# A change to a kernel

A Trainium2 kernel in raw Bass for eight cores. Each change is traced through the code before it is run; then its result is given, and at the end why.

## The inputs

From the reference program:

~~~python
D_MODEL = 1024
BATCH = 8
SEQ = 4096
DEPTH = 1
HEAD_DIM = 64
N_ATTN_HEADS = 8
N_GMLP_GROUPS = 8
D_ATTN = N_ATTN_HEADS * HEAD_DIM
D_GMLP = N_GMLP_GROUPS * HEAD_DIM
D_MIX = D_ATTN + D_GMLP
D_IN = 3 * D_ATTN + 2 * D_GMLP
DILATIONS = ((128, 1), (512, 4), (2048, 16))
ROPE_THETA = 500000.0
ROPE_DIM = HEAD_DIM // 4
CHUNK = 128
D_FF = 2816
CONV_WIDTH = 3
D_PLE = 256
LN_EPS = 1e-5
ALPHA = (2.0 * DEPTH) ** 0.25
BETA = (8.0 * DEPTH) ** -0.25
NEG_INF = -1e30
def setup_inputs(seed: int = 0) -> dict:
    key = jax.random.key(seed)
    ks = jax.random.split(key, 24)
    nrm = lambda k, shape, scale: jax.random.normal(k, shape, dtype=jnp.float32) * scale
    gain = lambda k, n: 1.0 + nrm(k, (DEPTH, n), 0.01)
    bias = lambda k, n: nrm(k, (DEPTH, n), 0.01)
    x = nrm(ks[0], (BATCH, SEQ, D_MODEL), 1.0)
    p = nrm(ks[1], (DEPTH, BATCH, SEQ, D_PLE), 1.0)
    offs = jax.random.randint(ks[2], (BATCH, 1), 0, 1024, dtype=jnp.int32)
    positions = offs + jnp.arange(SEQ, dtype=jnp.int32)[None, :]
    w_in = nrm(ks[3], (DEPTH, D_MODEL, D_IN), D_MODEL ** -0.5)
    col_scale = jnp.concatenate([jnp.ones((2 * D_ATTN,), jnp.float32),
                                 jnp.full((D_ATTN,), BETA, jnp.float32),
                                 jnp.ones((2 * D_GMLP,), jnp.float32)])
    w_in = w_in * col_scale
    return {
        "x": x,
        "p": p,
        "positions": positions,
        "w_in": w_in,
        "ln_z_g": gain(ks[4], D_GMLP),
        "ln_z_b": bias(ks[5], D_GMLP),
        "w_s": nrm(ks[6], (DEPTH, N_GMLP_GROUPS, CHUNK, CHUNK), CHUNK ** -0.5),
        "b_s": 1.0 + nrm(ks[7], (DEPTH, N_GMLP_GROUPS, CHUNK), 0.01),
        "w_o": nrm(ks[8], (DEPTH, D_MIX, D_MODEL), BETA * D_MIX ** -0.5),
        "ln1_g": gain(ks[9], D_MODEL),
        "ln1_b": bias(ks[10], D_MODEL),
        "w_ff_a": nrm(ks[11], (DEPTH, D_MODEL, D_FF), BETA * D_MODEL ** -0.5),
        "w_ff_b": nrm(ks[12], (DEPTH, D_MODEL, D_FF), BETA * D_MODEL ** -0.5),
        "conv_w": nrm(ks[13], (DEPTH, CONV_WIDTH, D_FF), CONV_WIDTH ** -0.5),
        "conv_b": bias(ks[14], D_FF),
        "w_ff_down": nrm(ks[15], (DEPTH, D_FF, D_MODEL), BETA * D_FF ** -0.5),
        "ln2_g": gain(ks[16], D_MODEL),
        "ln2_b": bias(ks[17], D_MODEL),
        "w_ple_gate": nrm(ks[18], (DEPTH, D_MODEL, D_MODEL), D_MODEL ** -0.5),
        "b_ple_gate": bias(ks[19], D_MODEL),
        "w_ple_in": nrm(ks[20], (DEPTH, D_PLE, D_MODEL), BETA * D_PLE ** -0.5),
        "ln3_g": gain(ks[21], D_MODEL),
        "ln3_b": bias(ks[22], D_MODEL),
    }
~~~

## The kernel

This version passes the check below. Parts that the changes do not touch are left out, as marked.

~~~python
import numpy as np
import concourse.bass as bass
import concourse.mybir as mybir
from concourse.bass_utils import run_bass_kernel_spmd
F32 = mybir.dt.float32
BF16 = mybir.dt.bfloat16
I32 = mybir.dt.int32
AF = mybir.ActivationFunctionType
ALU = mybir.AluOpType
S = 4096
D = 1024
DFF = 2816
NF = 22
DPLE = 256
ALPHA = float(2.0 ** 0.25)
EPS = 1e-5
PI = float(np.pi)
TWO_PI = float(2 * np.pi)
C1 = 6.28125
C2 = TWO_PI - C1
KB = 1024
HT = 2048
NPT = 6
LOOK = 2
NR = 16
PREF = 6
NCHUNK = 84
NW = 8
NVB = 20
class Tick:
    def __init__(self, nc, name):
        self.sem = nc.alloc_semaphore(name)
        self.n = 0
    def up(self, ins):
        ins.then_inc(self.sem, 1)
        self.n += 1
        return self.n
def attention_groups():
    out = []
    acc = 0
    for w in range(8):
        n16 = w // 4
        for hh in range(2):
            tiles = []
            blk = []
            for b in range(4):
                n = 4 * w + b
                sl = slice(128 * n, 128 * (n + 1))
                blk.append((sl, sl, slice(128 * b, 128 * (b + 1)), ("VB1", n % 8), b))
            tiles.append((blk, 128, "L"))
            blk = []
            for b in range(4):
                n = 4 * w + b
                if n:
                    blk.append((slice(128 * (n - 1), 128 * n), slice(128 * n, 128 * (n + 1)),
                                slice(128 * b, 128 * (b + 1)), ("VB1", (n - 1) % 8), b))
            tiles.append((blk, 128, "U"))
            blk = []
            for r in range(4):
                sl = slice(512 * w + r, 512 * (w + 1), 4)
                blk.append((sl, sl, slice(r, 512, 4), ("VB4", (w % 2) * 4 + r), r))
            tiles.append((blk, 128, "L"))
            if w:
                blk = []
                for r in range(4):
                    blk.append((slice(512 * (w - 1) + r, 512 * w, 4), slice(512 * w + r, 512 * (w + 1), 4),
                                slice(r, 512, 4), ("VB4", ((w - 1) % 2) * 4 + r), r))
                tiles.append((blk, 128, "U"))
            blk = []
            for r in range(16):
                blk.append((slice(2048 * n16 + r, 2048 * (n16 + 1), 16), slice(512 * w + r, 512 * (w + 1), 16),
                            slice(r, 512, 16), ("VB16", n16 * 16 + r), r))
            tiles.append((blk, 32, "L"))
            if n16:
                blk = []
                for r in range(16):
                    blk.append((slice(r, 2048, 16), slice(512 * w + r, 512 * (w + 1), 16),
                                slice(r, 512, 16), ("VB16", r), r))
                tiles.append((blk, 32, "U"))
            for gi, (blk, n, kind) in enumerate(tiles):
                out.append(dict(blk=blk, n=n, kind=kind, w=w, hh=hh, po=64 * hh, acc=acc, lo=blk[0][4] * n,
                                hi=(blk[-1][4] + 1) * n, first=gi == 0, last=gi == len(tiles) - 1,
                                window=gi == 0 and hh == 0))
            acc += 1
    return out
def build():
    nc = bass.Bass("TRN2", target_bir_lowering=False)
    def din(name, shape, dt=F32):
        return nc.dram_tensor(name, list(shape), dt, kind="ExternalInput").ap()
    x_d = din("x", [S, D])
    p_d = din("p", [S, DPLE])
    pos_d = din("pos", [1, S], I32)
    w_in_d = din("w_in", [D, 2560])
    w_sw_d = din("w_sw", [D, 1024])
    lzg_d = din("ln_z_g", [1, 512])
    lzb_d = din("ln_z_b", [1, 512])
    wsT_d = din("w_sT", [8, 128, 128])
    bs_d = din("b_s", [8, 128])
    wo_d = din("w_o", [D, D])
    LNP = ("ln1_g", "ln1_b", "ln2_g", "ln2_b", "ln3_g", "ln3_b", "b_ple_gate")
    ln_d = {nm: din(nm, [1, D]) for nm in LNP}
    wa_d = din("w_ff_a", [D, DFF])
    wb_d = din("w_ff_b", [D, DFF])
    cw_d = din("cw", [128, 3 * NF])
    cb_d = din("cb", [128, NF])
    wd_d = din("w_ff_down", [DFF, D])
    wg_d = din("w_ple_gate", [D, D])
    wp_d = din("w_ple_in", [DPLE, D])
    ident_d = din("ident", [128, 128])
    mL_d = din("maskL", [128, 128])
    mU_d = din("maskU", [128, 128])
    ropec_d = din("ropec", [128, 2])
    lnT_d = din("lnT", [128, 32])
    out_d = nc.dram_tensor("out", [S, D], F32, kind="ExternalOutput").ap()
    tape = nc.dram_tensor("tape", [NCHUNK, 128, D], BF16).ap()
    chunks = []
    for k in range(8):
        chunks.append((wo_d[128 * k:128 * (k + 1), :], False))
    for f in range(NF):
        chunks.append((wa_d[:, 128 * f:128 * (f + 1)], True))
        chunks.append((wb_d[:, 128 * f:128 * (f + 1)], True))
    for f in range(NF):
        chunks.append((wd_d[128 * f:128 * (f + 1), :], False))
    for k in range(8):
        chunks.append((wg_d[128 * k:128 * (k + 1), :], False))
    for k in range(2):
        chunks.append((wp_d[128 * k:128 * (k + 1), :], False))
    def sb(name, shape, dt, off):
        assert off % 32 == 0, (name, off)
        return nc.alloc_sbuf_tensor_at(name, list(shape), dt, offset=int(off))
    ps = nc.alloc_psum_tensor("ps", [128, 8, 512], F32)
    psb = ps.bitcast(BF16)
    CC = sb("CC", [128, 8, S], BF16, 16 * KB)
    TC = sb("TC", [128, S], F32, 48 * KB)
    TS = sb("TS", [128, S], F32, 64 * KB)
    c0 = 80 * KB
    identf = sb("identf", [128, 128], F32, c0)
    identb = sb("identb", [128, 128], BF16, c0 + 512)
    mL = sb("mL", [128, 128], BF16, c0 + 768)
    mU = sb("mU", [128, 128], BF16, c0 + 1024)
    ropec = sb("ropec", [128, 2], F32, c0 + 1280)
    lnst = sb("lnst", [128, 4, 2, 6], F32, c0 + 1312)
    lnmv = sb("lnmv", [128, 4, 4], F32, c0 + 1312 + 192)
    epsb = sb("epsb", [128, 1], F32, c0 + 1600)
    e0 = 146 * KB
    pos_i = sb("pos_i", [128, HT], I32, e0)
    pos_f = sb("pos_f", [128, HT], F32, e0 + 8 * KB)
    ang = sb("ang", [128, HT], F32, e0 + 16 * KB)
    a2 = sb("a2", [128, HT], F32, e0 + 24 * KB)
    ki = sb("ki", [128, HT], I32, e0 + 32 * KB)
    rr = sb("rr", [128, HT], F32, e0 + 40 * KB)
    tt_ = sb("tt_", [128, HT], F32, e0 + 48 * KB)
    XT = sb("XT", [128, 8, S], BF16, 82 * KB)
    Qt = sb("Qt", [128, S], BF16, 146 * KB)
    Kt = sb("Kt", [128, S], BF16, 154 * KB)
    Vt = sb("Vt", [128, S], BF16, 162 * KB)
    wbuf = [sb("wbuf%d" % i, [128, 8, 128], BF16, 170 * KB + 2 * KB * i) for i in range(4)]
    t1 = [sb("t1_%d" % i, [128, 512], F32, 178 * KB + 4 * KB * i) for i in range(2)]
    t2 = [sb("t2_%d" % i, [128, 512], F32, 180 * KB + 4 * KB * i) for i in range(2)]
    xs = [sb("xs%d" % i, [128, D], BF16, 186 * KB + 2 * KB * i) for i in range(2)]
    PT = [sb("PT%d" % i, [128, 512], BF16, 190 * KB + KB * i) for i in range(NPT)]
    VB = {
        "VB1": sb("VB1", [128, 8, 3, 64], BF16, 196 * KB),
        "VB4": sb("VB4", [128, 8, 3, 64], BF16, 199 * KB),
        "VB16": sb("VB16", [128, 32, 3, 64], BF16, 202 * KB),
    }
    rc = [sb("rc%d" % i, [128, 512], F32, 214 * KB + 2 * KB * i) for i in range(2)]
    g0 = 146 * KB
    wz = sb("wz", [128, 8, 512], BF16, g0)
    wu = [sb("wu%d" % c, [128, 8, 128], BF16, g0 + 8 * KB + 2 * KB * c) for c in range(4)]
    wsf = sb("wsf", [128, 8, 128], F32, g0 + 16 * KB)
    wsm = sb("wsm", [128, 8, 128], BF16, g0 + 20 * KB)
    bsb = sb("bsb", [128, 4, 128], F32, g0 + 22 * KB)
    lzg = sb("lzg", [128, 512], F32, g0 + 24 * KB)
    lzb = sb("lzb", [128, 512], F32, g0 + 26 * KB)
    ug = [sb("ug%d" % i, [128, 4, 512], F32, g0 + 28 * KB + 8 * KB * i) for i in range(2)]
    mx = [sb("mx%d" % i, [128, 4, 128], F32, g0 + 50 * KB + 2 * KB * i) for i in range(2)]
    zg = [sb("zg%d" % i, [128, 512], F32, g0 + 54 * KB + 2 * KB * i) for i in range(4)]
    zn = [sb("zn%d" % i, [128, 512], BF16, g0 + 62 * KB + KB * i) for i in range(4)]
    t0 = 82 * KB
    lnp = {nm: sb("lnp_" + nm, [128, D], F32, t0 + 4 * KB * i) for i, nm in enumerate(LNP)}
    x1s = [sb("x1_%d" % i, [128, 4, D], F32, 110 * KB + 16 * KB * i) for i in range(2)]
    gT = sb("gT", [128, NF, 512], BF16, 142 * KB)
    pT = sb("pT", [128, 2, 512], BF16, 164 * KB)
    ring = [sb("ring%d" % i, [128, D], BF16, 166 * KB + 2 * KB * i) for i in range(NR)]
    xr = sb("xr0", [128, D], F32, 198 * KB)
    pbt = [sb("pbt%d" % i, [128, DPLE], BF16, 202 * KB + 512 * i) for i in range(4)]
    abuf = [sb("abuf%d" % i, [128, 520], F32, 204 * KB + 2080 * i) for i in range(2)]
    cacc = [sb("cacc%d" % i, [128, 512], F32, 209 * KB + 2 * KB * i) for i in range(2)]
    gtmp = [sb("gtmp%d" % i, [128, D], F32, 213 * KB + 4 * KB * i) for i in range(2)]
    cw = sb("cw", [128, 3 * NF], F32, 221 * KB)
    cb = sb("cb", [128, NF], F32, 221 * KB + 288)
    halo = sb("halo", [128, NF, 2], F32, 221 * KB + 384)
    lnT = sb("lnT", [128, 32], F32, 221 * KB + 576)
    G = attention_groups()
    NG = len(G)
    def sem(name):
        return nc.alloc_semaphore(name)
    s_idf, s_idb, s_mL, s_mU, s_ropec = (sem(n) for n in ("idf", "idb", "maskl", "masku", "ropec_in"))
    s_pos, s_posf, s_rr, s_sin = (sem(n) for n in ("pos_in", "pos_read", "rr_made", "sin_done"))
    s_ones = sem("vb_ones")
    s_xs = [sem("xs_in%d" % j) for j in range(2)]
    s_xtp, s_xta, s_xtd = (sem(n) for n in ("xt_transposed", "xt_by_act", "xt_by_dve"))
    s_wb = [sem("wbuf_in%d" % i) for i in range(4)]
    s_qk, s_t2, s_rope = (sem(n) for n in ("qk_projected", "rope_read", "rope_done"))
    s_v, s_vcp, s_vbt, s_vb = (sem(n) for n in ("v_projected", "v_copied", "vb_transposed", "vb_copied"))
    s_sc, s_exp, s_mkp, s_mkd, s_pv = (sem(n) for n in ("scored", "exped", "masked_pool", "masked_dve", "pv_done"))
    s_acc, s_rc, s_norm = (sem(n) for n in ("acc_done", "recip_done", "attn_done"))
    s_tape = [sem("tape%d" % i) for i in range(4)]
    s_gw = [sem("gmlp_w%d" % i) for i in range(5)]
    s_wsf, s_lzg, s_lzb, s_bs = (sem(n) for n in ("wsf_in", "lzg_in", "lzb_in", "bs_in"))
    s_wsm, s_u, s_ug, s_z, s_zg = (sem(n) for n in ("wsm_made", "u_projected", "u_gelu", "z_projected", "z_gelu"))
    s_zmv, s_zsd, s_znm, s_znrm, s_zn = (sem(n) for n in ("z_meanvar", "z_std", "z_scales", "z_normed", "z_affine"))
    s_sp, s_mx, s_cg = (sem(n) for n in ("spatial_done", "mixed", "gmlp_out"))
    s_lnp = [sem("lnp_in%d" % i) for i in range(7)]
    s_cw, s_cb, s_lnT, s_halo0, s_eps = (sem(n) for n in ("cw_in", "cb_in", "lnT_in", "halo_zero", "eps_set"))
    s_ring = [sem("ring_in%d" % i) for i in range(NR)]
    s_ruse = sem("ring_used")
    s_xr, s_wo, s_x1a = (sem(n) for n in ("xr_in", "wo_done", "x1_added"))
    s_mv, s_sd, s_nmr, s_nrm = (sem(n) for n in ("ln_meanvar", "ln_std", "ln_scales", "ln_normed"))
    s_tr, s_cta, s_ctd, s_aff = (sem(n) for n in ("ln_transposed", "ct_by_act", "ct_by_dve", "ln_affine"))
    s_pb = [sem("p_in%d" % i) for i in range(4)]
    s_pt, s_pT = (sem(n) for n in ("p_transposed", "p_copied"))
    s_a, s_b, s_ab, s_hal, s_h0, s_cc, s_c2, s_gl, s_gt = (sem(n) for n in (
        "a_done", "b_done", "a_copied", "halo_saved", "halo_put", "conv_tap2", "conv_taps", "gelu_done", "gated"))
    s_dn, s_x2, s_gp, s_gb, s_sg, s_gm, s_x3 = (sem(n) for n in (
        "down_done", "x2_added", "gate_done", "gate_biased", "gate_sigmoid", "gate_times", "x3_added"))
    s_out = [[sem("out%d_%d" % (i, tt)) for tt in range(4)] for i in range(2)]
    def act_tiles(i):
        return (i + 1) // 2
    def mask_ap(g):
        src = mL if g["kind"] == "L" else mU
        nb = (g["hi"] - g["lo"]) // g["n"]
        if g["n"] == 128:
            return src[:, :].unsqueeze(1).broadcast_to([128, nb, 128])
        wl = g["w"] % 4
        return src[:, 32 * wl:32 * (wl + 1)].unsqueeze(1).broadcast_to([128, nb, 32])
    def mask_op(eng, gq, g):
        pt = PT[gq % NPT][:, g["lo"]:g["hi"]].rearrange("p (a b) -> p a b", b=g["n"])
        return eng.tensor_tensor(out=pt, in0=pt, in1=mask_ap(g), op=ALU.mult)
    def vb_plan(hp):
        first = []
        for n16 in range(2):
            for r8 in range(2):
                first.append(("VB16", n16 * 16 + r8 * 8,
                              [slice(2048 * n16 + r8 * 8 + q, 2048 * (n16 + 1), 16) for q in range(8)]))
        per_w = []
        for w in range(8):
            per_w.append([
                ("VB1", (4 * w) % 8, [slice(128 * (4 * w + b), 128 * (4 * w + b + 1)) for b in range(4)]),
                ("VB4", (w % 2) * 4, [slice(512 * w + r, 512 * (w + 1), 4) for r in range(4)]),
            ])
        return first, per_w
    def ring_wait(pe, m):
        pe.wait_ge(s_ring[m % NR], 16 * (m // NR + 1))
    def pe_program(pe):
        pe.wait_ge(s_idb, 16)
        for i in range(32):
            j = i % 2
            pe.wait_ge(s_xs[j], 16 * (i // 2 + 1))
            if i >= 2:
                pe.wait_ge(s_xta if j == 0 else s_xtd, i // 2)
            for k in range(8):
                ins = pe.transpose(out=psb[:, 4 + j, k * 128:(k + 1) * 128], in_=xs[j][:, k * 128:(k + 1) * 128],
                                   identity=identb[:])
            ins.then_inc(s_xtp, 1)
        def proj(bank, slot, t8):
            for kc in range(8):
                ins = pe.matmul(ps[:, bank, :], lhsT=wbuf[slot][:, kc, :], rhs=XT[:, kc, 512 * t8:512 * (t8 + 1)],
                                start=(kc == 0), stop=(kc == 7))
            return ins
        wn = 0
        for hp in range(4):
            for qk in range(2):
                sa, sw = wn % 4, (wn + 1) % 4
                pe.wait_ge(s_wb[sa], 16 * (wn // 4 + 1))
                pe.wait_ge(s_wb[sw], 16 * ((wn + 1) // 4 + 1))
                wn += 2
                for t8 in range(8):
                    g = 8 * qk + t8
                    if hp == 0 and qk == 0:
                        pe.wait_ge(s_xta, 2 * t8 + 2)
                        pe.wait_ge(s_xtd, 2 * t8 + 2)
                    if g >= 2:
                        pe.wait_ge(s_t2, 16 * hp + g - 1)
                    elif hp:
                        pe.wait_ge(s_vb, NVB * hp)
                    ba = 2 * (t8 % 2)
                    proj(ba, sa, t8)
                    proj(ba + 1, sw, t8).then_inc(s_qk, 1)
            sv = wn % 4
            pe.wait_ge(s_wb[sv], 16 * (wn // 4 + 1))
            wn += 1
            for t8 in range(8):
                if t8 < 2:
                    pe.wait_ge(s_t2, 16 * hp + 15 + t8)
                else:
                    pe.wait_ge(s_vcp, 8 * hp + t8 - 1)
                proj(2 * (t8 % 2), sv, t8).then_inc(s_v, 1)
            first, per_w = vb_plan(hp)
            nvb = 0
            def vb_transpose(plan):
                nonlocal nvb
                if nvb >= 2:
                    pe.wait_ge(s_vb, NVB * hp + nvb - 1)
                for q, sl in enumerate(plan[2]):
                    ins = pe.transpose(out=psb[:, nvb % 2, q * 128:(q + 1) * 128], in_=Vt[:, sl], identity=identb[:])
                ins.then_inc(s_vbt, 1)
                nvb += 1
            pe.wait_ge(s_vcp, 8 * (hp + 1))
            for plan in first:
                vb_transpose(plan)
            pe.wait_ge(s_rope, 16 * (hp + 1))
            def qk(q):
                g = G[q]
                gq = NG * hp + q
                if g["window"]:
                    for plan in per_w[g["w"]]:
                        vb_transpose(plan)
                if gq >= 2:
                    pe.wait_ge(s_exp, gq - 1)
                po, n = g["po"], g["n"]
                for ksl, qsl, cols, vb, pos in g["blk"]:
                    ins = pe.matmul(ps[:, 4 + gq % 2, pos * n:(pos + 1) * n], lhsT=Kt[po:po + 64, ksl],
                                    rhs=Qt[po:po + 64, qsl], start=True, stop=True)
                ins.then_inc(s_sc, 1)
            def pv(q):
                g = G[q]
                gq = NG * hp + q
                acc = 16 * hp + g["acc"]
                if gq % 2 == 0:
                    pe.wait_ge(s_mkp, gq // 2 + 1)
                else:
                    pe.wait_ge(s_mkd, gq // 2 + 1)
                if g["first"]:
                    if acc >= 2:
                        pe.wait_ge(s_norm, acc - 1)
                    if g["window"]:
                        pe.wait_ge(s_vb, NVB * hp + 4 + 2 * (g["w"] + 1))
                n, hh = g["n"], g["hh"]
                for bi, (ksl, qsl, cols, (nm, vi), pos) in enumerate(g["blk"]):
                    fin = g["last"] and bi == len(g["blk"]) - 1
                    ins = pe.matmul(ps[:, 6 + (acc + 1) % 2, cols],
                                    lhsT=VB[nm][:, vi, hh:hh + 2, :].rearrange("p a b -> p (a b)"),
                                    rhs=PT[gq % NPT][:, pos * n:(pos + 1) * n], start=g["first"] and bi == 0, stop=fin,
                                    skip_group_check=True)
                    if fin:
                        ins.then_inc(s_acc, 1)
                    elif bi == len(g["blk"]) - 1:
                        ins.then_inc(s_pv, 1)
            for q in range(LOOK):
                qk(q)
            for q in range(NG):
                pv(q)
                if q + LOOK < NG:
                    qk(q + LOOK)
        def u_proj(t8):
            for c in range(4):
                n = 4 * t8 + c
                if t8 == 0:
                    pe.wait_ge(s_gw[1 + c], 16)
                if n >= 2:
                    pe.wait_ge(s_ug, n - 1)
                else:
                    pe.wait_ge(s_vb, NVB * 4)
                for kc in range(8):
                    ins = pe.matmul(ps[:, c % 2, :], lhsT=wu[c][:, kc, :], rhs=XT[:, kc, 512 * t8:512 * (t8 + 1)],
                                    start=(kc == 0), stop=(kc == 7))
                ins.then_inc(s_u, 1)
        def z_proj(i):
            if i == 0:
                pe.wait_ge(s_gw[0], 16)
            if i >= 2:
                pe.wait_ge(s_zg, i - 1)
            for kc in range(8):
                ins = pe.matmul(ps[:, 2 + i % 2, :], lhsT=XT[:, kc, 128 * i:128 * (i + 1)], rhs=wz[:, kc, :],
                                start=(kc == 0), stop=(kc == 7))
            ins.then_inc(s_z, 1)
        def spatial(i):
            if i == 0:
                pe.wait_ge(s_wsm, 1)
            pe.wait_ge(s_zn, i + 1)
            if i >= 2:
                pe.wait_ge(s_mx, i - 1)
            for gp in range(4):
                for hf in range(2):
                    g = 2 * gp + hf
                    ins = pe.matmul(ps[64 * hf:64 * (hf + 1), 4 + i % 2, 128 * gp:128 * (gp + 1)],
                                    lhsT=zn[i % 4][:, 64 * g:64 * (g + 1)], rhs=wsm[:, g, :], start=True, stop=True)
            ins.then_inc(s_sp, 1)
        for i in range(34):
            if i < 32:
                if i % 4 == 0:
                    u_proj(i // 4)
                z_proj(i)
            if i >= 2:
                spatial(i - 2)
        pe.wait_ge(s_idf, 16)
        pe.wait_ge(s_cg, 32)
        pe.wait_ge(s_norm, 64)
        for w in range(NW):
            x1 = x1s[w % 2]
            m0 = NCHUNK * w
            def wo(tt):
                i = 4 * w + tt
                b0 = 2 * (tt % 2)
                if tt >= 2:
                    pe.wait_ge(s_x1a, 4 * w + tt - 1)
                elif w:
                    pe.wait_ge(s_x3, 4 * w - 1)
                else:
                    pe.wait_ge(s_mx, 32)
                for hf in range(2):
                    for k in range(8):
                        if tt == 0 and hf == 0:
                            ring_wait(pe, m0 + k)
                        ins = pe.matmul(ps[:, b0 + hf, :], lhsT=CC[:, k, 128 * i:128 * (i + 1)],
                                        rhs=ring[(m0 + k) % NR][:, 512 * hf:512 * (hf + 1)], start=(k == 0), stop=(k == 7))
                        if tt == 3 and hf == 1 and k < 7:
                            ins.then_inc(s_ruse, 1)
                ins.then_inc(s_wo, 1)
            def transposes(tt, n, b0):
                pe.wait_ge(s_nrm, n)
                for k in range(8):
                    ins = pe.transpose(out=ps[:, b0 + k // 4, (k % 4) * 128:(k % 4 + 1) * 128],
                                       in_=x1[:, tt, 128 * k:128 * (k + 1)], identity=identf[:])
                ins.then_inc(s_tr, 1)
            def wo_post(tt):
                if tt >= 2:
                    pe.wait_ge(s_cta, 32 * w + 4 * (tt - 1))
                    pe.wait_ge(s_ctd, 32 * w + 4 * (tt - 1))
                elif w:
                    pe.wait_ge(s_x3, 4 * w)
                transposes(tt, 12 * w + tt + 1, 4 + 2 * (tt % 2))
# ... lines 435 to 444 left out
            for tt in range(4):
                pe.wait_ge(s_pb[tt], 16 * (w + 1))
                for kc in range(2):
                    q = 2 * tt + kc
                    ins = pe.transpose(out=psb[:, 4, q * 128:(q + 1) * 128], in_=pbt[tt][:, 128 * kc:128 * (kc + 1)],
                                       identity=identb[:])
            ins.then_inc(s_pt, 1)
            pe.wait_ge(s_cta, 32 * w + 16)
            pe.wait_ge(s_ctd, 32 * w + 16)
            pe.wait_ge(s_x1a, 4 * w + 4)
            for f in range(NF):
                n = NF * w + f
                for half in range(2):
                    m = m0 + 8 + 2 * f + half
                    ring_wait(pe, m)
                    if f >= 2:
                        if half == 0:
                            pe.wait_ge(s_cc, n - 1)
                        else:
                            pe.wait_ge(s_gt, n - 1)
                    for kc in range(8):
                        ins = pe.matmul(ps[:, 2 * half + f % 2, :], lhsT=ring[m % NR][:, 128 * kc:128 * (kc + 1)],
                                        rhs=CC[:, kc, 512 * w:512 * (w + 1)], start=(kc == 0), stop=(kc == 7))
                    ins.then_inc(s_a if half == 0 else s_b, 1)
            for f in range(NF):
                m = m0 + 52 + f
                ring_wait(pe, m)
                pe.wait_ge(s_gt, NF * w + f + 1)
                if f == 0:
                    pe.wait_ge(s_gt, NF * (w + 1))
                    pe.wait_ge(s_pT, w + 1)
                for tt in range(4):
                    for hf in range(2):
                        ins = pe.matmul(ps[:, 2 * tt + hf, :], lhsT=gT[:, f, 128 * tt:128 * (tt + 1)],
                                        rhs=ring[m % NR][:, 512 * hf:512 * (hf + 1)], start=(f == 0), stop=(f == NF - 1))
                        if f == NF - 1 and hf == 1:
                            ins.then_inc(s_dn, 1)
                if f < NF - 1:
                    ins.then_inc(s_ruse, 1)
            def ln2_post(tt):
                transposes(tt, 12 * w + 4 + tt + 1, 2 * tt)
            def gate(tt):
                i = 4 * w + tt
                bg = 4 * (tt % 2)
                if tt >= 2:
                    pe.wait_ge(s_gm, 4 * w + tt - 1)
                pe.wait_ge(s_cta, 32 * w + 16 + 8 * (tt + 1) if tt < 2 else 32 * (w + 1))
                pe.wait_ge(s_ctd, 32 * w + 16 + 8 * (tt + 1) if tt < 2 else 32 * (w + 1))
                for hf in range(2):
                    for k in range(8):
                        m = m0 + 74 + k
                        if tt == 0 and hf == 0:
                            ring_wait(pe, m)
                        ins = pe.matmul(ps[:, bg + hf, :], lhsT=CC[:, k, 128 * i:128 * (i + 1)],
                                        rhs=ring[m % NR][:, 512 * hf:512 * (hf + 1)], start=(k == 0), stop=(k == 7))
                        if tt == 3 and hf == 1:
                            ins.then_inc(s_ruse, 1)
                for hf in range(2):
                    for k in range(2):
                        m = m0 + 82 + k
                        if tt == 0 and hf == 0:
                            ring_wait(pe, m)
                        ins = pe.matmul(ps[:, bg + 2 + hf, :], lhsT=pT[:, k, 128 * tt:128 * (tt + 1)],
                                        rhs=ring[m % NR][:, 512 * hf:512 * (hf + 1)], start=(k == 0), stop=(k == 1))
                        if tt == 3 and hf == 1 and k == 0:
                            ins.then_inc(s_ruse, 1)
                ins.then_inc(s_gp, 1)
            ln2_post(0)
            ln2_post(1)
            gate(0)
            ln2_post(2)
            ln2_post(3)
            gate(1)
            gate(2)
            gate(3)
    def act_program(act):
        act.wait_ge(s_ropec, 16)
        for h in range(2):
            cs = slice(h * HT, (h + 1) * HT)
            act.wait_ge(s_rr, 2 * h + 1)
            act.activation(out=TS[:, cs], in_=rr[:], func=AF.Sin, scale=ropec[:, 1:2]).then_inc(s_sin, 1)
            act.wait_ge(s_rr, 2 * h + 2)
            act.activation(out=TC[:, cs], in_=rr[:], func=AF.Sin).then_inc(s_sin, 1)
        for i in range(0, 32, 2):
            act.wait_ge(s_xtp, i + 1)
            act.copy(out=XT[:, :, 128 * i:128 * (i + 1)],
                     in_=psb[:, 4, :].rearrange("p (k c) -> p k c", c=128)).then_inc(s_xta, 1)
        lnc = Tick(nc, "act_chain")
        for hp in range(4):
            for t8 in range(8):
                act.wait_ge(s_v, 8 * hp + t8 + 1)
                act.copy(out=Vt[:, 512 * t8:512 * (t8 + 1)], in_=ps[:, 2 * (t8 % 2), :]).then_inc(s_vcp, 1)
            def exp(q):
                g = G[q]
                gq = NG * hp + q
                act.wait_ge(s_sc, gq + 1)
                if gq >= NPT:
                    old = gq - NPT
                    ends = 16 * (old // NG) + sum(x["last"] for x in G[:old % NG + 1])
                    act.wait_ge(s_acc, ends)
                    act.wait_ge(s_pv, old + 1 - ends)
                act.activation(out=PT[gq % NPT][:, g["lo"]:g["hi"]], in_=ps[:, 4 + gq % 2, g["lo"]:g["hi"]],
                               func=AF.Exp, scale=0.125).then_inc(s_exp, 1)
            def recip(q):
                g = G[q]
                acc = 16 * hp + g["acc"]
                dlo = 64 - g["po"]
                ri = (acc + 1) % 2
                act.wait_ge(s_acc, acc + 1)
                if acc >= 2:
                    act.wait_ge(s_norm, acc - 1)
                n = lnc.up(act.activation(out=rc[ri][dlo:dlo + 64, :], in_=ps[dlo:dlo + 64, 6 + ri, :], func=AF.Ln))
                act.wait_ge(lnc.sem, n)
                act.activation(out=rc[ri][dlo:dlo + 64, :], in_=rc[ri][dlo:dlo + 64, :], func=AF.Exp,
                               scale=-1.0).then_inc(s_rc, 1)
            for q in range(LOOK):
                exp(q)
            for q in range(NG):
                if G[q]["last"]:
                    recip(q)
                if q + LOOK < NG:
                    exp(q + LOOK)
        act.wait_ge(s_norm, 64)
        act.wait_ge(s_eps, 1)
        for i in range(32):
            if i % 4 == 0:
                t8 = i // 4
                for c in range(4):
                    n = 4 * t8 + c
                    act.wait_ge(s_u, n + 1)
                    if t8 >= 2:
                        act.wait_ge(s_cg, 4 * (t8 - 1))
                    act.activation(out=ug[t8 % 2][:, c, :], in_=ps[:, c % 2, :], func=AF.Gelu).then_inc(s_ug, 1)
            act.wait_ge(s_z, i + 1)
            if i >= 4:
                act.wait_ge(s_zn, i - 3)
            act.activation(out=zg[i % 4][:], in_=ps[:, 2 + i % 2, :], func=AF.Gelu).then_inc(s_zg, 1)
            sl = i % 4
            act.wait_ge(s_zmv, i + 1)
            act.activation(out=lnmv[:, sl, 2:3], in_=lnmv[:, sl, 1:2], func=AF.Sqrt, bias=epsb[:, 0:1]).then_inc(s_zsd, 1)
            act.wait_ge(s_znm, i + 1)
            act.activation(out=zg[i % 4][:], in_=zg[i % 4][:], func=AF.Identity, scale=lnmv[:, sl, 2:3],
                           bias=lnmv[:, sl, 3:4]).then_inc(s_znrm, 1)
        act.wait_ge(s_cw, 16)
        act.wait_ge(s_cb, 16)
        act.wait_ge(s_lnT, 16)
        for w in range(NW):
            x1 = x1s[w % 2]
            def norm(tt, n):
                sl = n % 4
                act.wait_ge(s_mv, n + 1)
                act.activation(out=lnmv[:, sl, 2:3], in_=lnmv[:, sl, 1:2], func=AF.Sqrt, bias=epsb[:, 0:1]).then_inc(s_sd, 1)
                act.wait_ge(s_nmr, n + 1)
                act.activation(out=x1[:, tt, :], in_=x1[:, tt, :], func=AF.Identity, scale=lnmv[:, sl, 2:3],
                               bias=lnmv[:, sl, 3:4]).then_inc(s_nrm, 1)
            def evict(tt, n, b0, base):
                i = 4 * w + tt
                act.wait_ge(s_tr, n)
                for k in range(8):
                    if (tt + k // 4) % 2 == 0:
                        act.activation(out=CC[:, k, 128 * i:128 * (i + 1)],
                                       in_=ps[:, b0 + k // 4, (k % 4) * 128:(k % 4 + 1) * 128], func=AF.Identity,
                                       scale=lnT[:, base + k:base + k + 1],
                                       bias=lnT[:, base + 8 + k:base + 9 + k]).then_inc(s_cta, 1)
            def wo_post(tt):
                evict(tt, 8 * w + tt + 1, 4 + 2 * (tt % 2), 0)
            norm(0, 12 * w)
            norm(1, 12 * w + 1)
            wo_post(0)
            norm(2, 12 * w + 2)
            wo_post(1)
            norm(3, 12 * w + 3)
            wo_post(2)
            wo_post(3)
            for f in range(NF):
                n = NF * w + f
                aj = f % 2
                act.wait_ge(s_a, n + 1)
                if n >= 2:
                    act.wait_ge(s_c2, n - 1)
                    act.wait_ge(s_hal, n - 1)
                act.copy(out=abuf[aj][:, 2:514], in_=ps[:, f % 2, :]).then_inc(s_ab, 1)
                if n >= 2:
                    act.wait_ge(s_gt, n - 1)
                act.activation(out=cacc[aj][:], in_=ps[:, f % 2, :], func=AF.Identity,
                               scale=cw[:, 2 * NF + f:2 * NF + f + 1], bias=cb[:, f:f + 1]).then_inc(s_cc, 1)
                act.wait_ge(s_c2, n + 1)
                act.activation(out=cacc[aj][:], in_=cacc[aj][:], func=AF.Gelu).then_inc(s_gl, 1)
            def ln2_post(tt):
                evict(tt, 8 * w + 4 + tt + 1, 2 * tt, 16)
            def gate(tt):
                act.wait_ge(s_gb, 4 * w + tt + 1)
                act.activation(out=gtmp[tt % 2][:], in_=gtmp[tt % 2][:], func=AF.Sigmoid).then_inc(s_sg, 1)
                norm(tt, 12 * w + 8 + tt)
            for tt in range(4):
                norm(tt, 12 * w + 4 + tt)
            ln2_post(0)
            ln2_post(1)
            gate(0)
            ln2_post(2)
            ln2_post(3)
            gate(1)
            gate(2)
            gate(3)
    def dve_program(dve):
# ... lines 650 to 691 left out
        for hp in range(4):
            for qk in range(2):
                for t8 in range(8):
                    n = 16 * hp + 8 * qk + t8
                    st = t8 % 2
                    cs = slice(512 * t8, 512 * (t8 + 1))
                    dve.wait_ge(s_qk, n + 1)
                    if n >= 2:
# ... lines 700 to 705 left out
            def vb_copy(plan):
                nonlocal nvb
                nm, idx, toks = plan
                cnt = len(toks)
                dve.wait_ge(s_vbt, NVB * hp + nvb + 1)
                dve.tensor_copy(out=VB[nm][:, idx:idx + cnt, 0:3:2, :],
                                in_=psb[:, nvb % 2, 0:cnt * 128].rearrange("p (q a b) -> p q a b", a=2, b=64)).then_inc(s_vb, 1)
                nvb += 1
            for plan in first:
                vb_copy(plan)
            def mask(q):
                g = G[q]
                gq = NG * hp + q
                if g["window"]:
                    for plan in per_w[g["w"]]:
                        vb_copy(plan)
                if gq % 2:
                    dve.wait_ge(s_mU, 16)
                    dve.wait_ge(s_mL, 16)
                    dve.wait_ge(s_exp, gq + 1)
                    mask_op(dve, gq, g).then_inc(s_mkd, 1)
            for q in range(LOOK):
                mask(q)
            for q in range(NG):
                g = G[q]
                if g["last"]:
                    acc = 16 * hp + g["acc"]
                    po, w, ri = g["po"], g["w"], (acc + 1) % 2
                    dve.wait_ge(s_rc, acc + 1)
                    dve.tensor_tensor(out=CC[po:po + 64, hp, 512 * w:512 * (w + 1)], in0=ps[po:po + 64, 6 + ri, :],
                                      in1=rc[ri][64 - po:128 - po, :], op=ALU.mult).then_inc(s_norm, 1)
                if q + LOOK < NG:
                    mask(q + LOOK)
        def stats(src, chunks, slot, made):
            for c in range(chunks):
                n = ch.up(dve.bn_stats(out=lnst[:, slot, c, :], in_=src(c)))
            dve.wait_ge(ch.sem, n)
            dve.bn_aggr(out=lnmv[:, slot, 0:2], in_=lnst[:, slot, 0:chunks, :]).then_inc(made, 1)
        def scales(slot, std, made, n):
            dve.wait_ge(std, n + 1)
            k = ch.up(dve.reciprocal(out=lnmv[:, slot, 2:3], in_=lnmv[:, slot, 2:3]))
            dve.wait_ge(ch.sem, k)
            dve.tensor_scalar(out=lnmv[:, slot, 3:4], in0=lnmv[:, slot, 0:1], scalar1=lnmv[:, slot, 2:3], scalar2=-1.0,
                              op0=ALU.mult, op1=ALU.mult).then_inc(made, 1)
# ... lines 750 to 753 left out
        for i in range(34):
            if i < 32:
                sl = i % 4
                dve.wait_ge(s_zg, i + 1)
                if i >= 4:
                    dve.wait_ge(s_znrm, i - 3)
                stats(lambda c: zg[i % 4][:], 1, sl, s_zmv)
                scales(sl, s_zsd, s_znm, i)
            if i >= 2:
                j = i - 2
# ... lines 764 to 773 left out
        for w in range(NW):
            x1 = x1s[w % 2]
            def norm(tt, n, added, have):
                sl = n % 4
                dve.wait_ge(added, have)
                if n >= 4:
                    dve.wait_ge(s_nrm, n - 3)
                stats(lambda c: x1[:, tt, 512 * c:512 * (c + 1)], 2, sl, s_mv)
                scales(sl, s_sd, s_nmr, n)
            def evict(tt, n, b0, base):
                i = 4 * w + tt
                dve.wait_ge(s_tr, n)
                for k in range(8):
                    if (tt + k // 4) % 2:
                        dve.tensor_scalar(out=CC[:, k, 128 * i:128 * (i + 1)],
                                          in0=ps[:, b0 + k // 4, (k % 4) * 128:(k % 4 + 1) * 128],
                                          scalar1=lnT[:, base + k:base + k + 1], scalar2=lnT[:, base + 8 + k:base + 9 + k],
                                          op0=ALU.mult, op1=ALU.add).then_inc(s_ctd, 1)
            def halves(ap):
                return ap.rearrange("p (a b) -> p a b", a=2)
            def wo(tt):
                i = 4 * w + tt
                b0 = 2 * (tt % 2)
                dve.wait_ge(s_xr, 16 * (i + 1))
                dve.wait_ge(s_wo, i + 1)
                if w >= 2:
                    dve.wait_ge(s_out[w % 2][tt], 16 * (w // 2))
                dve.scalar_tensor_tensor(out=halves(x1[:, tt, :]), in0=halves(xr[:]), scalar=ALPHA, in1=ps[:, b0:b0 + 2, :],
                                         op0=ALU.mult, op1=ALU.add).then_inc(s_x1a, 1)
                norm(tt, 12 * w + tt, s_x1a, i + 1)
            def wo_post(tt):
                evict(tt, 8 * w + tt + 1, 4 + 2 * (tt % 2), 0)
# ... lines 806 to 831 left out
            def ln2(tt):
                i = 4 * w + tt
                dve.wait_ge(s_dn, i + 1)
                dve.wait_ge(s_aff, 12 * w + tt + 1)
                dve.scalar_tensor_tensor(out=halves(x1[:, tt, :]), in0=halves(x1[:, tt, :]), scalar=ALPHA,
                                         in1=ps[:, 2 * tt:2 * tt + 2, :], op0=ALU.mult, op1=ALU.add).then_inc(s_x2, 1)
                norm(tt, 12 * w + 4 + tt, s_x2, i + 1)
            def ln2_post(tt):
                evict(tt, 8 * w + 4 + tt + 1, 2 * tt, 16)
# ... lines 841 to 867 left out
    def pool_program(pool):
# ... lines 869 to 880 left out
        def load_w(src):
            nonlocal wn
            sl = wn % 4
            pool.dma_start(out=wbuf[sl][:], in_=src.rearrange("(kc p) c -> p kc c", p=128)).then_inc(s_wb[sl], 16)
            wn += 1
        for hp in range(4):
            for qk in range(2):
# ... lines 888 to 893 left out
                for t8 in range(8):
                    n = 16 * hp + 8 * qk + t8
                    st = t8 % 2
                    dest = Kt if qk else Qt
                    pool.wait_ge(s_t2, n + 1)
                    pool.tensor_tensor(out=dest[:, 512 * t8:512 * (t8 + 1)], in0=t1[st][:], in1=t2[st][:],
# ... lines 900 to 908 left out
            for q in range(NG):
                gq = NG * hp + q
                if gq % 2 == 0:
                    if gq == 0:
                        pool.wait_ge(s_mL, 16)
                        pool.wait_ge(s_mU, 16)
                    pool.wait_ge(s_exp, gq + 1)
                    mask_op(pool, gq, G[q]).then_inc(s_mkp, 1)
        pool.wait_ge(s_norm, 64)
        pool.dma_start(out=wz[:], in_=w_in_d[:, 2048:2560].rearrange("(kc p) c -> p kc c", p=128)).then_inc(s_gw[0], 16)
# ... lines 919 to 946 left out
            def affine(tt, gn, bn):
                n = pc.up(pool.tensor_tensor(out=x1[:, tt, :], in0=x1[:, tt, :], in1=lnp[gn][:], op=ALU.mult))
                pool.wait_ge(pc.sem, n)
                pool.tensor_tensor(out=x1[:, tt, :], in0=x1[:, tt, :], in1=lnp[bn][:], op=ALU.add).then_inc(s_aff, 1)
# ... lines 951 to 1018 left out
        def ring_upto(n):
            nonlocal m
            while m <= min(n + PREF, NW * NCHUNK - 1):
                if m >= NR:
                    used(m - NR)
                sp.dma_start(out=ring[m % NR][:], in_=tape[m % NCHUNK]).then_inc(s_ring[m % NR], 16)
                m += 1
# ... lines 1026 to 1045 left out
        def _(pe):
            pe_program(pe)
        @block.scalar
        def _(act):
            act_program(act)
        @block.vector
        def _(dve):
            dve_program(dve)
        @block.gpsimd
        def _(pool):
            pool_program(pool)
        @block.sync
        def _(sp):
            sp_program(sp)
# ... lines 1060 to 1109 left out
_NC_CACHE = {}
def kernel(**inputs):
    sh = _prep_shared(inputs)
    x = np.asarray(inputs["x"], dtype=np.float32)
    p = np.asarray(inputs["p"], dtype=np.float32)
    pos = np.asarray(inputs["positions"], dtype=np.int32)
    in_maps = []
    for b in range(8):
        m = dict(sh)
        m["x"] = np.ascontiguousarray(x[b])
        m["p"] = np.ascontiguousarray(p[0, b])
        m["pos"] = np.ascontiguousarray(pos[b:b + 1])
        in_maps.append(m)
    nc = build()
    res = run_bass_kernel_spmd(nc, in_maps, core_ids=list(range(8)))
# ... lines 1125 to 1127 left out
~~~

## The check

Each version is built for the chip and then run in the instruction-level simulator with its race detector on. The run must end, and the outputs must be finite and agree with the reference within bounds. A version can fail by a data race, a semaphore race, a deadlock, NaN or inf, wrong values, a read of memory that it has not written, or a refusal by the build. The simulator fills memory that was never written with NaN and refuses most reads of bytes that still belong to an earlier tile.

## Change 1, to the kernel above

~~~diff
--- before.py
+++ after.py
@@ -21,7 +21,8 @@
 KB = 1024
 HT = 2048
 NPT = 6
-LOOK = 2
+LOOK = 4
+SCB = (4, 5, 2, 3)
 NR = 16
 PREF = 6
 NCHUNK = 84
@@ -46,25 +47,25 @@
             for b in range(4):
                 n = 4 * w + b
                 sl = slice(128 * n, 128 * (n + 1))
-                blk.append((sl, sl, slice(128 * b, 128 * (b + 1)), ("VB1", n % 8), b))
+                blk.append((sl, sl, slice(128 * b, 128 * (b + 1)), ("VB1", n % 12), b))
             tiles.append((blk, 128, "L"))
             blk = []
             for b in range(4):
                 n = 4 * w + b
                 if n:
                     blk.append((slice(128 * (n - 1), 128 * n), slice(128 * n, 128 * (n + 1)),
-                                slice(128 * b, 128 * (b + 1)), ("VB1", (n - 1) % 8), b))
+                                slice(128 * b, 128 * (b + 1)), ("VB1", (n - 1) % 12), b))
             tiles.append((blk, 128, "U"))
             blk = []
             for r in range(4):
                 sl = slice(512 * w + r, 512 * (w + 1), 4)
-                blk.append((sl, sl, slice(r, 512, 4), ("VB4", (w % 2) * 4 + r), r))
+                blk.append((sl, sl, slice(r, 512, 4), ("VB4", (w % 3) * 4 + r), r))
             tiles.append((blk, 128, "L"))
             if w:
                 blk = []
                 for r in range(4):
                     blk.append((slice(512 * (w - 1) + r, 512 * w, 4), slice(512 * w + r, 512 * (w + 1), 4),
-                                slice(r, 512, 4), ("VB4", ((w - 1) % 2) * 4 + r), r))
+                                slice(r, 512, 4), ("VB4", ((w - 1) % 3) * 4 + r), r))
                 tiles.append((blk, 128, "U"))
             blk = []
             for r in range(16):
@@ -160,8 +161,8 @@
     xs = [sb("xs%d" % i, [128, D], BF16, 186 * KB + 2 * KB * i) for i in range(2)]
     PT = [sb("PT%d" % i, [128, 512], BF16, 190 * KB + KB * i) for i in range(NPT)]
     VB = {
-        "VB1": sb("VB1", [128, 8, 3, 64], BF16, 196 * KB),
-        "VB4": sb("VB4", [128, 8, 3, 64], BF16, 199 * KB),
+        "VB1": sb("VB1", [128, 12, 3, 64], BF16, 196 * KB),
+        "VB4": sb("VB4", [128, 12, 3, 64], BF16, 218 * KB),
         "VB16": sb("VB16", [128, 32, 3, 64], BF16, 202 * KB),
     }
     rc = [sb("rc%d" % i, [128, 512], F32, 214 * KB + 2 * KB * i) for i in range(2)]
@@ -247,8 +248,8 @@
         per_w = []
         for w in range(8):
             per_w.append([
-                ("VB1", (4 * w) % 8, [slice(128 * (4 * w + b), 128 * (4 * w + b + 1)) for b in range(4)]),
-                ("VB4", (w % 2) * 4, [slice(512 * w + r, 512 * (w + 1), 4) for r in range(4)]),
+                ("VB1", (4 * w) % 12, [slice(128 * (4 * w + b), 128 * (4 * w + b + 1)) for b in range(4)]),
+                ("VB4", (w % 3) * 4, [slice(512 * w + r, 512 * (w + 1), 4) for r in range(4)]),
             ])
         return first, per_w
     def ring_wait(pe, m):
@@ -317,11 +318,11 @@
                 if g["window"]:
                     for plan in per_w[g["w"]]:
                         vb_transpose(plan)
-                if gq >= 2:
-                    pe.wait_ge(s_exp, gq - 1)
+                if gq >= 4:
+                    pe.wait_ge(s_exp, gq - 3)
                 po, n = g["po"], g["n"]
                 for ksl, qsl, cols, vb, pos in g["blk"]:
-                    ins = pe.matmul(ps[:, 4 + gq % 2, pos * n:(pos + 1) * n], lhsT=Kt[po:po + 64, ksl],
+                    ins = pe.matmul(ps[:, SCB[gq % 4], pos * n:(pos + 1) * n], lhsT=Kt[po:po + 64, ksl],
                                     rhs=Qt[po:po + 64, qsl], start=True, stop=True)
                 ins.then_inc(s_sc, 1)
             def pv(q):
@@ -543,7 +544,7 @@
                     ends = 16 * (old // NG) + sum(x["last"] for x in G[:old % NG + 1])
                     act.wait_ge(s_acc, ends)
                     act.wait_ge(s_pv, old + 1 - ends)
-                act.activation(out=PT[gq % NPT][:, g["lo"]:g["hi"]], in_=ps[:, 4 + gq % 2, g["lo"]:g["hi"]],
+                act.activation(out=PT[gq % NPT][:, g["lo"]:g["hi"]], in_=ps[:, SCB[gq % 4], g["lo"]:g["hi"]],
                                func=AF.Exp, scale=0.125).then_inc(s_exp, 1)
             def recip(q):
                 g = G[q]
~~~

### Trace

1. The hunks in order.
   - Constants: `LOOK` 2→4, and `SCB = (4, 5, 2, 3)` is new, naming PSUM banks for scores.
   - `attention_groups`: VB1 indices go mod 8 → mod 12, and VB4 windows go mod 2 → mod 3.
   - SBUF: VB1 and VB4 grow from 8 to 12 slots; VB4 moves from 199 KB to 218 KB.
   - `vb_plan`: the same moduli for the copy targets.
   - PE `qk`: the `s_exp` wait becomes `gq - 3` for `gq >= 4`, and the bank is `SCB[gq % 4]`.
   - ACT `exp`: reads the same bank.

2. Group counts. For w=0 each head has 4 tiles (L, U with b=1..3, L, L16), for w=1..3 it has 5, for w=4..7 it has 6. That is 4+15+24 = 43 per head, so NG = 86. Since 86 % 4 = 2, pair hp=1 starts with gq=86 in bank 2, gq=87 in bank 3, gq=88 in bank 4. PE and ACT both use the global gq, so the rotation agrees between them.

3. Score bank reuse. Group gq writes the bank of gq-4. `pe.wait_ge(s_exp, gq - 3)` means exps 0..gq-4 are complete: gq=4 waits 1, gq=86 waits 83 (exp 82, also bank 2), gq=343 waits 340. Each exp reads exactly `lo:hi`, which its matmuls wrote; for w=0 U, lo=128 and pos starts at 1. The count is exact.

4. Do scores in banks 2 and 3 collide with projections at the start of a pair? Q and K use banks 0/1 and 2/3, and V uses 0 and 2. Before any score, PE passes `pe.wait_ge(s_vcp, 8 * (hp + 1))`, so ACT has read all V from bank 2. It also passes `pe.wait_ge(s_rope, 16 * (hp + 1))`, and the Pool rope add follows `pool.wait_ge(s_t2, n + 1)`, so DVE has finished with bank 3; V projection also waits for `s_t2` up to 16*hp+16. The first four scores of hp=0 need no exp wait. Banks 4/5 were freed by the `s_xta`/`s_xtd` waits.

5. Next pair's projections: for hp=1, t8=1, PE writes banks 2 and 3 after `s_vb >= 20*hp`. Could exps still read them? In hp=0 their last users are gq 82 (bank 2) and 83 (bank 3). PE has already issued pv(84) and pv(85) behind `s_mkp >= 43` and `s_mkd >= 43`. Each mask waits on `s_exp, gq + 1`, so exps 0..85 had completed. The chain orders the write.

6. After attention. u_proj uses banks 0/1, still behind `s_vb, NVB * 4`. z_proj writes bank 2 after `s_gw[0]`, whose load Pool issues after `pool.wait_ge(s_norm, 64)`. That postdates every exp. For spatial, banks 4/5 follow the same chain. VB transposes stay in banks 0/1, never score banks, so no new engine pair meets there.

7. PT with NPT=6 and LOOK=4. The exp of gq overwrites slot gq-6, and waits for both `s_acc >= ends` and `s_pv >= old + 1 - ends`. For gq=6, old=0: ends=0, so s_pv >= 1, the completion of pv(0). For gq=9, old=3: ends=1, s_acc >= 1 and s_pv >= 3. Exactly one increment per pv goes to one of the two, so both thresholds together mean pv(old) is complete.

8. Deadlock search. PE runs pv(q) then qk(q+4); ACT runs recip(q), exp(q+4); DVE runs norm(q), mask(q+4). For q=3 (last of acc 0): recip needs pv(3), which needs mask 3, which DVE or Pool reaches without a norm because masks 0..3 are primed and 4..6 follow. exp(7) needs pv(1). At acc 2, pv(8) needs `s_norm >= 1`, made at DVE trip 3. `s_norm` and `s_rc` always refer to groups behind PE. No cycle appears.

9. VB transposes under the longer lookahead. Window w=1 begins at q=8; PE transposes it after pv(4). Plan nvb=6 waits `s_vb >= 5`, nvb=7 waits 6, and both belong to w=0's copies or earlier. DVE copies at mask(8), trip 4, after norm at trip 3. pv(8) waits `s_vb >= 4+2*2 = 8`. For w=7 the last count is 20, equal to NVB.

10. VB slot overwrite. Copy w overwrites window w-3, last read by U tiles of window w-2. The copy waits `s_vbt`; its transposes follow pv(qw-4) on PE, and the Trainium skill states that matmuls start and complete in program order. Window w-1 has at least 8 groups, so w-2 is entirely done. With the old two-window rotation, the U4 tile of w-1 at qw-2 would have remained unread, so the third window is needed. Indices: w=2 takes 8..11, w=3 wraps to 0..3, and at n=12, (n-1)%12=11 is the right previous block. At a pair change every pv is issued before the new transposes.

11. Space. VB1 is 12*3*64*2 = 4608 B: 200704..205312, below VB16 at 206848. VB16 is 12288 B and ends at 219136, where rc begins; rc ends at 223232, which is 218 KB. VB4 runs 223232..227840, under 224 KB = 229376. Both offsets are multiples of 32.

12. What else owns VB4's new bytes? `gtmp[1]` covers 217..221 KB and is a tail buffer. `cw`, `cb`, `halo`, `lnT` occupy 221 KB to 221 KB+704, inside VB4 slots 8 and 9. If they were filled before attention ended, w=2 copies would destroy them. Their loads and the halo clear are in left-out lines; the readers printed, `act.wait_ge(s_cw, 16)` and the two after it, stand after the gMLP loop. No printed line loads early, but none closes this either.

13. The middle column of VB (ones) must exist for slots 8..11. The fill behind `s_ones` is left out; `VB[nm]` is addressed by name everywhere printed, so the move itself changes no name. VB1's new bytes up to 200.5 KB lie within `tt_` (194..202 KB), which its old bytes also overlapped, so the setup hazard is of the same range. The extent of the fill cannot be read.

14. Weighing: banks, slots, semaphores and order close with exact counts, and no certain fault is met. The residual risk is the 704 bytes at 221 KB and the ones fill, both unseen. The riskiest printed access is the hp=1 projection into banks 2/3, closed by the mask waits in pv. The forecast is that the version passes.

Verdict before the run: it passes the check (chance of passing: 66 in 100).

### Result

The version passed the check. It also gave the right result on a Trainium2 chip.

## Why change 1 passed

A near version failed with a data race:

~~~text
RaceCondition: Single-core race (core 0)
WRITE(VB4_82) without proper synchronization with prior op READ(VB4_82) which is PE instruction #857, but this WRITE is only synchronized with PE instructions through #844.
Prior Instruction I-1162 :  PE Matmult out=[dt.float32@ps_set+3072:[[4096, 128], [4, 128]]] in=[dt.bfloat16@PT4_79_set:[[512, 128], [1, 128]], dt.bfloat16@VB4_82_set+64:[[1536, 128], [1, 128]]] start_tensor_calc=False stop_tensor_calc=False tile_size=(128, 128) tile_position=(0, 0) 
Current Instruction I-21007 : DVE TensorCopy out=[dt.bfloat16@VB4_82_set:[[1536, 128], [192, 4], [128, 2], [1, 64]]] in=[dt.bfloat16@ps_set+1024:[[8192, 128], [1, 512]]]  update:S[vb_copied]++1
~~~

From that version to this one (the hunks that bear on the fault; one other is left out):

~~~diff
--- before.py
+++ after.py
@@ -55,10 +55,10 @@
                 if n:
                     blk.append((slice(128 * (n - 1), 128 * n), slice(128 * n, 128 * (n + 1)),
-                                slice(128 * b, 128 * (b + 1)), ("VB1", (n - 1) % 8), b))
+                                slice(128 * b, 128 * (b + 1)), ("VB1", (n - 1) % 12), b))
             tiles.append((blk, 128, "U"))
             blk = []
             for r in range(4):
                 sl = slice(512 * w + r, 512 * (w + 1), 4)
-                blk.append((sl, sl, slice(r, 512, 4), ("VB4", (w % 2) * 4 + r), r))
+                blk.append((sl, sl, slice(r, 512, 4), ("VB4", (w % 3) * 4 + r), r))
             tiles.append((blk, 128, "L"))
             if w:
@@ -66,5 +66,5 @@
                 for r in range(4):
                     blk.append((slice(512 * (w - 1) + r, 512 * w, 4), slice(512 * w + r, 512 * (w + 1), 4),
-                                slice(r, 512, 4), ("VB4", ((w - 1) % 2) * 4 + r), r))
+                                slice(r, 512, 4), ("VB4", ((w - 1) % 3) * 4 + r), r))
                 tiles.append((blk, 128, "U"))
             blk = []
@@ -162,6 +162,6 @@
     PT = [sb("PT%d" % i, [128, 512], BF16, 190 * KB + KB * i) for i in range(NPT)]
     VB = {
-        "VB1": sb("VB1", [128, 8, 3, 64], BF16, 196 * KB),
-        "VB4": sb("VB4", [128, 8, 3, 64], BF16, 199 * KB),
+        "VB1": sb("VB1", [128, 12, 3, 64], BF16, 196 * KB),
+        "VB4": sb("VB4", [128, 12, 3, 64], BF16, 218 * KB),
         "VB16": sb("VB16", [128, 32, 3, 64], BF16, 202 * KB),
     }
@@ -249,6 +249,6 @@
         for w in range(8):
             per_w.append([
-                ("VB1", (4 * w) % 8, [slice(128 * (4 * w + b), 128 * (4 * w + b + 1)) for b in range(4)]),
-                ("VB4", (w % 2) * 4, [slice(512 * w + r, 512 * (w + 1), 4) for r in range(4)]),
+                ("VB1", (4 * w) % 12, [slice(128 * (4 * w + b), 128 * (4 * w + b + 1)) for b in range(4)]),
+                ("VB4", (w % 3) * 4, [slice(512 * w + r, 512 * (w + 1), 4) for r in range(4)]),
             ])
         return first, per_w
~~~

The riskiest place is the reuse of a VB4 slot. With `LOOK = 4`, the transposes of window w run inside `qk(q + LOOK)`, right after pv(qw-4). The copy that follows waits only on `s_vbt`, so PE is known finished only that far.

In the hunks shown, the near version differs only in VB1 and VB4 size, modulus and VB4's place. There `(w % 2) * 4` sends window 2 to slots 0 to 3, which held window 0. Window 2 starts at group 18, so its transposes follow pv(14).

The reported read uses PT4, bank 6 and `start_tensor_calc=False`, with lhsT offset 64. That fits group 16 (16 % 6 = 4), window 1's "U" VB4 tile for head 1, which still reads window 0. It runs after pv(14), hence PE instruction #857 beyond #844. With the old `LOOK = 2`, the transposes followed pv(16), which protected the two-window rotation.

`(w % 3) * 4` now sends window 2 to slots 8 to 11. Slots 0 to 3 return only at window 3 (group 28, after pv(24)), well past group 16. The rule comes from the code; in-order matmul completion comes from the TensorE page. VB1's last old read is group 14, already issued, so VB4 is the deciding buffer.

The trace in hindsight. Step 10 decided it: it named the very tile that the near version's message reports, and the third window that frees it. One number there is too general: "the U4 tile of w-1 at qw-2" holds when w-1 is 1 to 3. When w-1 is 4 to 6 the window has six tiles and U4 is at qw-3, also not yet issued after pv(qw-4). The other numbers recount correctly.

Steps 12 and 13 left two doubts resting on left-out lines: early loads into the 704 bytes at 221 KB, and the ones in slots 8 to 11. The pass in the simulator and the right result on a chip settle both for this version.

To carry over. When the lookahead of a software pipeline grows, check every buffer filled inside the lookahead, not only the score banks: find the last reader of the slot being refilled and check that it is known complete at the point that the refill waits for (here, with matmuls and transposes all on PE and completing in order, that it is issued before that point).
